# A change to a kernel

A Trainium2 kernel in Tile for eight cores. Each change is traced through the code before it is run; then its result is given, and at the end why.

## The inputs

From the reference program:

~~~python
D_MODEL = 1024
BATCH = 1
SEQ = 2048
DEPTH = 2
GRID_W = 64
CTX_LEN = 256
BRANCH_W = D_MODEL // 4
D_MIX = 4 * BRANCH_W
MLA_V_DIM = 64
MLA_HEADS = BRANCH_W // MLA_V_DIM
MLA_NOPE_DIM = 64
MLA_ROPE_DIM = 32
MLA_QK_DIM = MLA_NOPE_DIM + MLA_ROPE_DIM
MLA_Q_RANK = 192
MLA_KV_RANK = 128
GQA_HEAD_DIM = 64
GQA_HEADS = BRANCH_W // GQA_HEAD_DIM
GQA_KV_HEADS = GQA_HEADS // 2
CHUNK = 128
CM_GROUPS = 4
CM_GDIM = BRANCH_W // CM_GROUPS
FNET_GROUPS = 4
Q_BLOCK = 128
ROPE_THETA = 10000.0
EPS = 1e-6
IN_SPLITS = (
    MLA_Q_RANK, MLA_KV_RANK, MLA_ROPE_DIM, BRANCH_W,
    GQA_HEADS * GQA_HEAD_DIM, GQA_KV_HEADS * GQA_HEAD_DIM, GQA_KV_HEADS * GQA_HEAD_DIM, BRANCH_W,
    BRANCH_W, BRANCH_W, BRANCH_W,
    BRANCH_W, BRANCH_W,
)
IN_WIDTH = sum(IN_SPLITS)
SPLIT_IDX = tuple(sum(IN_SPLITS[: i + 1]) for i in range(len(IN_SPLITS) - 1))
kernel_name = "hybrid_parallel_groups_mla_gqa_gmlp_fnet_dit"
_drawn_inputs = setup_float32
def setup_float32(seed: int = 0) -> dict:
    key = jax.random.key(0)
    ks = jax.random.split(key, 24)
    f32 = jnp.float32
    def nrm(k, shape, scale):
        return jax.random.normal(k, shape, f32) * scale
    def gain(k, shape):
        return 1.0 + 0.02 * jax.random.normal(k, shape, f32)
    L, D = DEPTH, D_MODEL
    return {
        "x": nrm(ks[0], (BATCH, SEQ, D), 1.0),
        "c": nrm(ks[1], (BATCH, D), 1.0),
        "ctx": nrm(ks[2], (BATCH, CTX_LEN, D), 1.0),
        "c_ctx": nrm(ks[3], (D,), 1.0),
        "norm_g": gain(ks[4], (L, D)),
        "w_mod": nrm(ks[5], (L, D, 3 * D), 0.5 * D ** -0.5),
        "b_mod": nrm(ks[6], (L, 3 * D), 0.02),
        "w_in": nrm(ks[7], (L, D, IN_WIDTH), D ** -0.5),
        "mla_q_norm": gain(ks[8], (L, MLA_Q_RANK)),
        "mla_w_uq": nrm(ks[9], (L, MLA_Q_RANK, MLA_HEADS * MLA_QK_DIM), MLA_Q_RANK ** -0.5),
        "mla_kv_norm": gain(ks[10], (L, MLA_KV_RANK)),
        "mla_w_ukv": nrm(ks[11], (L, MLA_KV_RANK, MLA_HEADS * (MLA_NOPE_DIM + MLA_V_DIM)), MLA_KV_RANK ** -0.5),
        "mla_qn": gain(ks[12], (L, MLA_QK_DIM)),
        "mla_kn": gain(ks[13], (L, MLA_QK_DIM)),
        "gqa_qn": gain(ks[14], (L, GQA_HEAD_DIM)),
        "gqa_kn": gain(ks[15], (L, GQA_HEAD_DIM)),
        "cm_ln_g": gain(ks[16], (L, BRANCH_W)),
        "cm_ln_b": nrm(ks[17], (L, BRANCH_W), 0.02),
        "cm_w_s": nrm(ks[18], (L, CM_GROUPS, CHUNK, CHUNK), CHUNK ** -0.5),
        "cm_b_s": gain(ks[19], (L, CM_GROUPS, CHUNK)),
        "fnet_w": nrm(ks[20], (L, BRANCH_W, BRANCH_W), BRANCH_W ** -0.5),
        "w_out": nrm(ks[21], (L, D_MIX, D), D_MIX ** -0.5),
    }
def setup_float32(seed=0):
    import zlib
    import numpy as np
    out = dict(_drawn_inputs(seed))
    spreads = {}
    factors = {'ctx': 8.0,
     'c_ctx': 8.0,
     'norm_g': 7.781,
     'b_mod': 2.866,
     'mla_q_norm': 21.376,
     'mla_w_uq': 5.269,
     'mla_kv_norm': 24.051,
     'mla_qn': 8.0,
     'mla_kn': 8.0,
     'gqa_qn': 8.0,
     'gqa_kn': 8.0,
     'cm_ln_g': 8.0,
     'cm_ln_b': 8.0,
     'cm_b_s': 8.0}
    for name, (base, spread) in spreads.items():
        noise = np.random.default_rng([zlib.crc32(name.encode()), seed]).standard_normal(out[name].shape)
        drawn = base * np.exp(spread * noise) if base else spread * noise
        out[name] = __import__('jax').numpy.asarray(drawn.astype(out[name].dtype))
    for name, factor in factors.items():
        out[name] = (out[name] * factor).astype(out[name].dtype)
    return out
def setup_inputs():
    return {k: jnp.asarray(v).astype(jnp.bfloat16) for k, v in setup_float32(0).items()}
~~~

## The kernel

This version passes the check below. Parts that the changes do not touch are left out, as marked.

~~~python
import contextlib
import numpy as np
import ml_dtypes
import concourse.bass as bass
from concourse import mybir
BF = mybir.dt.bfloat16
F32 = mybir.dt.float32
HF = mybir.dt.float16
ALU = mybir.AluOpType
ACTF = mybir.ActivationFunctionType
AX = mybir.AxisListType
EPS = 1e-6
AXES = ("core_a", "core_b", "hbm")
GRP = [list(range(8))]
NT = 288
VW = 646
# ... lines 17 to 32 left out
def _consts():
    off, parts = {}, []
    pos = 0
    def add(name, a):
# ... lines 37 to 77 left out
    cc = np.kron(np.eye(2), np.cos(ang)) * (0.5 / 8)
# ... lines 79 to 82 left out
def _rope_tabs():
    def tab(d, pos):
# ... lines 85 to 105 left out
def _dft_tabs():
# ... lines 107 to 111 left out
    for r in range(8):
# ... lines 113 to 118 left out
        outc[r, :, :, 0] = np.cos(a).transpose(1, 0, 2) / 16
        outc[r, :, :, 1] = np.sin(a).transpose(1, 0, 2) / 16
    return _bf(out.reshape(8, 128, 8192)), _bf(outc.reshape(8, 128, 128))
def kernel(tc, ins, outs):
    nc = tc.nc
    ins = {k: v[tuple(slice(None) for _ in v.shape)] for k, v in ins.items()}
    cb_np, off, ncb = _consts()
    tm_np, tg_np = _rope_tabs()
    df_np, dfc_np = _dft_tabs()
    cb_d = nc.inline_tensor(cb_np, name="cb")
    tm_d = nc.inline_tensor(tm_np, name="tabm")
# ... lines 130 to 136 stand in the diff
    lnsc_d = nc.inline_tensor(ln_np, name="lnsc")
    def D(t):
        return t[:] if not isinstance(t, bass.AP) else t
    with (
        tc.sbuf_pool(name="cst", bufs=1) as cst,
        tc.psum_pool(name="ps", bufs=1) as ps,
        contextlib.ExitStack() as es,
    ):
        st_es = contextlib.ExitStack()
        st = st_es.enter_context(tc.sbuf_pool(name="st", bufs=1))
        pid = nc.sync.partition_id()
        dma = nc.sync.dma_start
        def A(name="a"):
# ... lines 150 to 166 stand in the diff
        dma(out=vr[38:40, 0:96], in_=ins["mla_qn"][:, :])
        dma(out=vr[40:42, 0:96], in_=ins["mla_kn"][:, :])
# ... lines 169 to 189 stand in the diff
                if nm == "w0":
                    u = cst.tile([128, 2, 384], BF, name=f"wuq_{l}", tag="wuq")
                    dma(out=u[:, 0, :], in_=ins["mla_w_uq"][l, 0:128, :])
                    dma(out=u[0:64, 1, :], in_=ins["mla_w_uq"][l, 128:192, :])
                    W["uq"] = u
# ... lines 195 to 240 stand in the diff
        qm = cst.tile([128, 4, NT], HF, name="qm")
# ... lines 242 to 295 stand in the diff
            for kk in range(2):
                k = 2 * k2 + kk
                for h in range(2):
                    nc.tensor.transpose(out=tpx[:, kk, h * 128 : h * 128 + 128], in_=xin[:, h, k * 128 : k * 128 + 128], identity=ident)
                nc.tensor.transpose(out=tpx[:, kk, 256:288], in_=cin[:, k * 128 : k * 128 + 128], identity=C("ident", 32, 32))
            if k2 % 2:
# ... lines 302 to 329 stand in the diff
            def gcol(i, n=128, lo=0):
                return vc_[lo:n, i : i + 1]
            sm = 96.0 ** -0.5
            sg = 64.0 ** -0.5
# ... lines 334 to 347 stand in the diff
                sq = wk.tile([128, 4, NT], BF, name="sq", tag="sq", bufs=2)
                nc.scalar.activation(sq[:], xT[:, s_, :], ACTF.Square)
                for k in range(4 * q4, 4 * q4 + 4):
                    nc.tensor.matmul(ssx[:, 0:NT], lhsT=ones, rhs=sq[:, k % 4, :], start=k == 0, stop=k == 7)
            rx = wk.tile([128, NT], F32, name="rx", tag="rx", bufs=1)
            nc.scalar.activation(rx[:], ssx[:, 0:NT], ACTF.Ln, bias=EPS, scale=1.0 / 1024)
            nc.scalar.activation(rx[:], rx[:], ACTF.Exp, scale=-0.5)
            hx = wk.tile([128, 8, NT], HF, name="hx", tag="hx", bufs=1)
            for k in range(8):
                tx = wk.tile([128, NT], F32, name="tx", tag="tx", bufs=2)
                nc.vector.tensor_mul(tx[:], xT[:, k, :], rx[:])
                Ax, sx = Amod[:, l, 0, k : k + 1], modc[:, l, k, 0:1]
# ... lines 360 to 368 stand in the diff
            TOK = [(0, 128), (128, 128), (256, 32)]
            pkv = A()
            proj(pkv[:, 0:NT], W["w0"], 192, 128)
            sqkv = wk.tile([128, NT], BF, name="sqkv", tag="sqs")
            nc.scalar.activation(sqkv[:], pkv[:, 0:NT], ACTF.Square)
            pk2 = MM()
            proj(pk2[:, 0:NT], W["w1"], 256, 128)
            pcr = MM()
            proj(pcr[0:64, 512 : 512 + NT], W["w0"], 128, 64)
            proj(pcr[64:96, 512 : 512 + NT], W["w0"], 320, 32)
# ... lines 379 to 390 left out
            nc.vector.tensor_copy(cqs[:, 0, 0:NQ], pcr[:, 0:NQ])
            nc.vector.tensor_copy(cqs[0:64, 1, 0:NQ], pcr[0:64, 512 : 512 + NQ])
            nc.scalar.activation(sqcq[:, 0, 0:NQ], cqs[:, 0, 0:NQ], ACTF.Square)
            nc.scalar.activation(sqcq[0:64, 1, 0:NQ], cqs[0:64, 1, 0:NQ], ACTF.Square)
            def head_norm(groups, rh, n):
                sst = ps.tile([128, 512], F32, name="psv", tag="pv", bufs=1)
                nmm = sum(g["m"] for g in groups)
                i = 0
# ... lines 399 to 435 stand in the diff
                    for j in range(2):
                        h = h0 + j
                        nc.tensor.matmul(p[0:64, j * 512 : j * 512 + NT], lhsT=W["ukv"][:, h * 128 : h * 128 + 64], rhs=ckvn[:], start=True, stop=True)
                        nc.tensor.matmul(p[64:96, j * 512 : j * 512 + NT], lhsT=cb[64:96, off["ident"] + 64 : off["ident"] + 96], rhs=kr[64:96, :], start=True, stop=True)
                    return p[0:96, :].rearrange("p (m t) -> p m t", m=2)[:, :, 0:NT]
# ... lines 441 to 456 stand in the diff
            )
            v1w = W["ukv"][:].rearrange("p (h c) -> p h c", h=4)[:, :, 64:128]
            for ti, (t0, tn) in enumerate(TOK):
                p = A()
                nf = 256
                for k in range(8):
                    nc.tensor.matmul(p[0:tn, 256:384], lhsT=hx[:, k, t0 : t0 + tn], rhs=W["w1"][:, k, 384:512], start=k == 0, stop=k == 7)
                nc.tensor.matmul(p[0:tn, 0:256], lhsT=ckvn[:, t0 : t0 + tn], rhs=v1w, start=True, stop=True)
                dst = xv[:, ti, 0:390] if ti < 2 else xc[:, 0:390]
                nc.vector.tensor_copy(dst.rearrange("p (h c) -> p h c", c=65)[:, :, 0:64], p[0:tn, 0:384].rearrange("p (h c) -> p h c", c=64))
                if ti < 2 or not last:
                    pf = A()
                    for k in range(8):
                        nc.tensor.matmul(pf[0:tn, 0:256], lhsT=hx[:, k, t0 : t0 + tn], rhs=W["w2"][:, k, :], start=k == 0, stop=k == 7)
                    dst = xv[:, ti, 390:646] if ti < 2 else xc[:, 390:646]
# ... lines 472 to 475 left out
            for ti, (t0, tn) in enumerate(TOK):
                if ti == 2 and last:
                    continue
                p = A()
                for k in range(8):
                    nc.tensor.matmul(p[0:tn, 0:256], lhsT=hx[:, k, t0 : t0 + tn], rhs=W["w4"][:, k, 512:768], start=k == 0, stop=k == 7)
                st = wk.tile([128, 6], F32, name="st", tag="st")
                nc.vector.bn_stats(st[0:tn, :], p[0:tn, 0:256])
                nc.vector.bn_aggr(mv[0:tn, ti, :], st[0:tn, :])
                nc.scalar.activation(rs[0:tn, ti : ti + 1], mv[0:tn, ti, 1:2], ACTF.Ln, bias=EPS)
                nc.scalar.activation(rs[0:tn, ti : ti + 1], rs[0:tn, ti : ti + 1], ACTF.Exp, scale=-0.5)
# ... lines 487 to 503 stand in the diff
            for i in range(4):
                nc.gpsimd.dma_start(out=vcx[32 * i : 32 * i + 32, :, :], in_=Call[:].rearrange("p (n i) c -> p n i c", i=4)[:, :, i, :])
            sscq = A()
            nc.tensor.matmul(sscq[:, 0:NQ], lhsT=ones, rhs=sqcq[:, 0, 0:NQ], start=True, stop=False)
            nc.tensor.matmul(sscq[:, 0:NQ], lhsT=C("ones", 128, 64), rhs=sqcq[0:64, 1, 0:NQ], start=False, stop=True)
            rcq = wk.tile([128, NT], F32, name="rcq", tag="rkv", bufs=1)
            nc.scalar.activation(rcq[:, 0:NQ], sscq[:, 0:NQ], ACTF.Ln, bias=EPS, scale=1.0 / 192)
            nc.scalar.activation(rcq[:, 0:NQ], rcq[:, 0:NQ], ACTF.Exp, scale=-0.5)
            cqn = wk.tile([128, 2, NT], HF, name="cqn", tag="cqn", bufs=1)
            nc.vector.scalar_tensor_tensor(out=cqn[:, 0, 0:NQ], in0=cqs[:, 0, 0:NQ], scalar=gcol(34 + l), in1=rcq[:, 0:NQ], op0=ALU.mult, op1=ALU.mult)
# ... lines 514 to 517 left out
            def mk_q1(h0):
                def f():
                    p = MM()
                    for j in range(2):
                        h = h0 + j
                        nc.tensor.matmul(p[0:96, j * 512 : j * 512 + NQ], lhsT=W["uq"][:, 0, h * 96 : h * 96 + 96], rhs=cqn[:, 0, 0:NQ], start=True, stop=False)
                        nc.tensor.matmul(p[0:96, j * 512 : j * 512 + NQ], lhsT=W["uq"][0:64, 1, h * 96 : h * 96 + 96], rhs=cqn[0:64, 1, 0:NQ], start=False, stop=True)
                    return p[0:96, :].rearrange("p (m t) -> p m t", m=2)[:, :, 0:NQ]
                return f
            def mk_q2():
                p = MM()
                for j in range(2):
                    proj(p[:, j * 512 : j * 512 + NQ], W["w1"], 128 * j, 128, NQ)
# ... lines 531 to 547 stand in the diff
            )
            G = wk.tile([128, 8, NT], BF, name="G", tag="G", bufs=1)
            uT = wk.tile([128, 2, NT], BF, name="uT", tag="uT", bufs=1)
            for gi, (wn, c0) in enumerate((("w3", 0), ("w4", 0), ("w4", 768), ("w5", 0))):
                for j in range(2):
                    p = A()
                    proj(p[:, 0:NQ], W[wn], c0 + 128 * j, 128, NQ)
                    th = wk.tile([128, NT], BF, name="th", tag="us")
                    nc.scalar.activation(th[:, 0:NQ], p[:, 0:NQ], ACTF.Tanh, scale=0.5)
                    nc.vector.scalar_tensor_tensor(out=G[:, 2 * gi + j, 0:NQ], in0=th[:, 0:NQ], scalar=1.0, in1=p[:, 0:NQ], op0=ALU.add, op1=ALU.mult)
            for j in range(2):
                p = A()
# ... lines 560 to 565 stand in the diff
                    for gg in range(2):
                        g = 2 * j + gg
                        o = p[64 * gg : 64 * gg + 64, half * 128 : half * 128 + 128]
                        nc.tensor.matmul(o, lhsT=vn[:, half, g * 64 : g * 64 + 64], rhs=wsT[:, l * 4 + g, :], start=True, stop=False)
# ... lines 570 to 576 stand in the diff
                nc.tensor.matmul(p[:, 0:256], lhsT=C("cc", 128), rhs=W["fw"][:, i, :], start=True, stop=True)
                nc.tensor.matmul(p[:, 256:512], lhsT=C("sc", 128), rhs=W["fw"][:, i, :], start=True, stop=True)
                nc.vector.tensor_copy(M12[:, i, :, :], p[:].rearrange("p (a c) -> p a c", a=2))
            def vx(kt):
                R, half = kt // 2, kt % 2
                return Vall[:, R, half * VW : half * VW + VW]
            def kvh(h):
                return h if h < 4 else 4 + (h - 4) // 2
            def k_pass2(h, kt):
                if kt < 16:
                    R, half = kt // 2, kt % 2
# ... lines 588 to 599 left out
            att = wk.tile([128, 2, 512], BF, name="att", tag="att", bufs=1)
            def p1(h, c):
# ... lines 602 to 610 left out
                else:
# ... lines 612 to 615 left out
                    P = 96 if h < 4 else 64
                    nc.vector.tensor_reduce(nmz[:, 2 * (h // 4) + h % 2, :, P], mx[:], axis=AX.X, op=ALU.max, negate=True)
            def row(h):
                q, P = qa(h)
# ... lines 620 to 623 left out
            def p2(h, c):
                q, _ = qa(h)
                m = 4 if c < 4 else 2
                pt = wk.tile([128, 4, 256], BF, name="pt", tag="pt", bufs=4)
# ... lines 628 to 632 left out
            def pv(h, c):
                pt = pts.pop((h, c))
# ... lines 635 to 681 left out
            if not last:
                for hb in range(2):
                    p = A()
                    for i in range(4):
                        h = 4 * hb + i
                        q, P = qa(h)
                        nc.tensor.matmul(p[32 * i : 32 * i + 32, 0:256], lhsT=q[:, 256:288], rhs=Kc[:, kvh(h), :], start=True, stop=True)
                    nm = wk.tile([128, 1], HF, name="nmc", tag="nm")
                    nc.vector.tensor_reduce(nm[:], p[:, 0:256], axis=AX.X, op=ALU.max, negate=True)
                    rowp = A()
                    P = 96 if hb == 0 else 64
                    nc.tensor.matmul(rowp[P : P + 1, 0:128], lhsT=nm[:], rhs=ident, start=True, stop=True)
                    dst = (qm if hb == 0 else qg)[P : P + 1, :, 256:288]
                    nc.vector.tensor_copy(dst, rowp[P : P + 1, 0:128].rearrange("p (h t) -> p h t", h=4))
                p = A()
                for h in range(8):
                    q, P = qa(h)
# ... lines 699 to 715 left out
                for i in range(4):
                    nc.tensor.transpose(out=tpc[:, i, :], in_=attc[:, i * 128 : i * 128 + 128], identity=C("ident", 32, 32))
                nc.vector.tensor_mul(yT[:, 0:4, 256:288], tpc[:], G[:, 0:4, 256:288])
                for j in range(2):
                    p = A()
                    for gg in range(2):
                        g = 2 * j + gg
                        o = p[64 * gg : 64 * gg + 64, 0:32]
                        for n in range(2):
                            nc.tensor.matmul(o, lhsT=vcx[:, n, VW + g * 64 : VW + 64 + g * 64], rhs=wsTn[:, n, g, :], start=n == 0, stop=False)
# ... lines 726 to 732 stand in the diff
                    for kt in range(2):
                        nc.tensor.matmul(p[:, 0:64], lhsT=vcx[:, kt, 390 + ct * 128 : 518 + ct * 128], rhs=dfc[:, kt, :], start=kt == 0, stop=kt == 1)
                    nc.vector.tensor_copy(ABc[:, ct, :], p[:, 0:64])
                for j in range(2):
                    p = A()
# ... lines 738 to 745 left out
            if last:
                xo = wk.tile([128, 8, 256], BF, name="xo", tag="hx", bufs=1)
            for d in range(8):
                p = A()
                for k in range(8):
                    nc.tensor.matmul(p[:, 0:NQ], lhsT=wo[:, k, d * 128 : d * 128 + 128], rhs=yT[:, k, 0:NQ], start=k == 0, stop=k == 7)
                gtx = modc[:, l, 16 + d, 0:1]
                dst = xo[:, d, :] if last else xT[:, d, 0:256]
                nc.vector.scalar_tensor_tensor(out=dst, in0=p[:, 0:256], scalar=gtx, in1=xT[:, d, 0:256], op0=ALU.mult, op1=ALU.add)
                if not last:
# ... lines 756 to 762 stand in the diff
            tpo = ps.tile([128, 8, 128], BF, name="pso", tag="a", bufs=3)
            for d in range(8):
                nc.tensor.transpose(out=tpo[:, d, :], in_=xo[:, d, h * 128 : h * 128 + 128], identity=ident)
            nc.vector.tensor_copy(xtm[:, h, :], tpo[:].rearrange("p a b -> p (a b)"))
        ov = outs[0][0].rearrange("(r h p) d -> p r h d", r=8, h=2)
        oall = [cst.tile([128, 8, 1024], BF, name="oall0", tag="Kall"), cst.tile([128, 8, 1024], BF, name="oall1", tag="Vall")]
        with tc.collective(replica_groups=GRP, shared_outs=[o[:] for o in oall], sems=2) as cc:
            for h in range(2):
                inc = cc.remote_dma_broadcast_einops(oall[h][:], xtm[:, h, :], remote_sem=cc.sems[h], repeat="R p f -> S p R f")
                cc.wait_inc(cc.sems[h], inc, acquire=[oall[h][:]])
# ... lines 773 to 775 left out
~~~

## The check

Each version is built for the chip and then run in the instruction-level simulator with its race detector on. The run must end, and the outputs must be finite and agree with the reference within bounds. A version can fail by a data race, a semaphore race, a deadlock, NaN or inf, wrong values, a read of memory that it has not written, or a refusal by the build. The simulator fills memory that was never written with NaN and refuses most reads of bytes that still belong to an earlier tile. Tile gives a tile its slot at its first write; tiles of one tag take their slots in the order in which the code first writes them, while other ready work may be reordered; a deadlock over slots is found when the kernel is built.

## Change 1, to the kernel above

~~~diff
--- before.py
+++ after.py
@@ -130,7 +130,10 @@
     tg_d = nc.inline_tensor(tg_np, name="tabg")
     df_d = nc.inline_tensor(df_np, name="dftx")
     dfc_d = nc.inline_tensor(dfc_np, name="dftc")
-    idf_d = nc.inline_tensor(np.eye(4, dtype=np.float32), name="idf")
+    idf_d = nc.inline_tensor(np.eye(48, dtype=np.float32), name="idf")
+    ki_np = np.zeros((32, 8, 6, NT), np.float16)
+    ki_np[0, :, 0:4] = 1
+    ki_d = nc.inline_tensor(ki_np.reshape(32, 8 * 6 * NT), name="kinit")
     ln_np = np.zeros((8, 1), np.float32)
     ln_np[:4] = 1 / 96.0
     ln_np[4:] = 1 / 64.0
@@ -150,17 +153,27 @@
             return ps.tile([128, 512], F32, name="psa", tag="a", bufs=3)
         def MM():
             return ps.tile([128, 1024], F32, name="psm", tag="mm", bufs=2)
-        vr = st.tile([64, 128], BF, name="vr")
-        nc.vector.memset(vr[:], 0.0)
-        dma(out=vr[0:8, :], in_=ins["c"].rearrange("o (k p) -> (o k) p", p=128))
-        dma(out=vr[8:16, :], in_=ins["c_ctx"].rearrange("(k p) -> k p", p=128))
+        def after(ins_, prev, sync=True):
+            cl = mybir.DependencyClass.Sync if sync else mybir.DependencyClass.NoSync
+            tc.add_manual_dep(ins_.ins, prev.ins.name, mybir.DependencyInfo(cl, mybir.DependencyReason.DATA), reason="order")
+        vc0 = st.tile([16, 128], BF, name="vc0")
+        dma(out=vc0[0:8, :], in_=ins["c"].rearrange("o (k p) -> (o k) p", p=128))
+        dma(out=vc0[8:16, :], in_=ins["c_ctx"].rearrange("(k p) -> k p", p=128))
         cb = cst.tile([128, ncb], BF, name="cbs")
         dma(out=cb[:], in_=cb_d[:])
+        wm = cst.tile([128, 2, 8, 384], BF, name="wm", tag="Vall")
+        dma(out=wm[:, 0], in_=ins["w_mod"][0].rearrange("(k p) c -> p k c", p=128))
+        bm = st.tile([2, 2, 384], BF, name="bm")
+        dma(out=bm[:], in_=ins["b_mod"].partition_broadcast(2))
         xin = st.tile([128, 2, 1024], BF, name="xin")
         dma(out=xin[:], in_=ins["x"][0].rearrange("(h p) d -> p h d", p=128))
         cin = st.tile([32, 1024], BF, name="cin")
         dma(out=cin[:], in_=ins["ctx"][0])
+        vr = st.tile([64, 128], BF, name="vr")
+        nc.vector.memset(vr[:], 0.0)
         dma(out=vr[16:32, :], in_=ins["norm_g"].rearrange("l (k p) -> (l k) p", p=128))
+        idf = st.tile([48, 48], F32, name="idfs")
+        dma(out=idf[:], in_=idf_d[:])
         dma(out=vr[32:34, :], in_=ins["mla_kv_norm"][:, :])
         dma(out=vr[34:36, :], in_=ins["mla_q_norm"][:, 0:128])
         dma(out=vr[36:38, 0:64], in_=ins["mla_q_norm"][:, 128:192])
@@ -169,21 +182,12 @@
         for o in (0, 64):
             dma(out=vr[42:44, o : o + 64], in_=ins["gqa_qn"][:, :])
             dma(out=vr[44:46, o : o + 64], in_=ins["gqa_kn"][:, :])
-        idf = st.tile([4, 4], F32, name="idfs")
-        dma(out=idf[:], in_=idf_d[:])
-        bm = st.tile([2, 2, 384], BF, name="bm")
-        dma(out=bm[:], in_=ins["b_mod"].partition_broadcast(2))
-        wm = []
-        for l in range(2):
-            w = st.tile([128, 8, 384], BF, name=f"wm{l}")
-            dma(out=w[:], in_=ins["w_mod"][l].rearrange("(k p) c -> p k c", p=128))
-            wm.append(w)
         lnsc = cst.tile([8, 1], F32, name="lnscs")
         dma(out=lnsc[:], in_=lnsc_d[:])
         WG = {"w0": (0, 352), "w1": (608, 512), "w2": (2144, 256), "w3": (352, 256), "w4": (1120, 1024), "w5": (2400, 256)}
-        def load_w(l):
-            W = {}
-            for nm, (c0, n) in WG.items():
+        def load_w(l, names, W):
+            for nm in names:
+                c0, n = WG[nm]
                 w = cst.tile([128, 8, n], BF, name=f"{nm}_{l}", tag=nm)
                 dma(out=w[:], in_=ins["w_in"][l, :, c0 : c0 + n].rearrange("(k p) c -> p k c", p=128))
                 W[nm] = w
@@ -195,46 +199,26 @@
                     u = cst.tile([128, 512], BF, name=f"wukv_{l}", tag="wukv")
                     dma(out=u[:], in_=ins["mla_w_ukv"][l])
                     W["ukv"] = u
+        def load_fw(l, W):
             fw = cst.tile([128, 2, 256], BF, name=f"fw_{l}", tag="fw")
             dma(out=fw[:], in_=ins["fnet_w"][l].rearrange("(k p) c -> p k c", p=128))
             W["fw"] = fw
-            return W
         def load_wo(l):
             wo = cst.tile([128, 8, 1024], BF, name=f"wo_{l}", tag="w4")
             dma(out=wo[:], in_=ins["w_out"][l].rearrange("(k p) c -> p k c", p=128))
             return wo
-        W0 = load_w(0)
-        tabm = cst.tile([96, 2, NT], F32, name="tabms")
-        dma(out=tabm[:], in_=tm_d[bass.ds(pid, 1), :, :].rearrange("o p (a t) -> (o p) a t", a=2))
-        tabg = cst.tile([128, 2, NT], F32, name="tabgs")
-        dma(out=tabg[:], in_=tg_d[bass.ds(pid, 1), :, :].rearrange("o p (a t) -> (o p) a t", a=2))
-        cws = st.tile([128, 8, 128], BF, name="cws")
-        dma(out=cws[:], in_=ins["cm_w_s"].rearrange("l g p q -> p (l g) q"))
-        p0 = (pid % 4) * 32
-        cwc = st.tile([32, 4, 128], BF, name="cwc")
-        dma(out=cwc[:], in_=ins["cm_w_s"][0, :, bass.ds(p0, 32), :].rearrange("g p q -> p g q"))
-        cbs = cst.tile([1, 8, 128], BF, name="cbsr")
-        dma(out=cbs[:], in_=ins["cm_b_s"].rearrange("l g p -> (l g p)").unsqueeze(0).rearrange("o (a p) -> o a p", p=128))
-        cbc = cst.tile([1, 4, 32], BF, name="cbcr")
-        dma(out=cbc[:], in_=ins["cm_b_s"][0:1, :, bass.ds(p0, 32)])
-        lng = cst.tile([128, 2, 256], BF, name="lng")
-        dma(out=lng[:], in_=ins["cm_ln_g"].partition_broadcast(128))
-        lnb = cst.tile([128, 2, 256], BF, name="lnb")
-        dma(out=lnb[:], in_=ins["cm_ln_b"].partition_broadcast(128))
         def load_dfx(i):
             t = cst.tile([128, 4, 512], BF, name="dfxs", tag="dfx", bufs=2)
             dma(out=t[:], in_=df_d[bass.ds(pid, 1), :, i * 2048 : i * 2048 + 2048].rearrange("o p (a t) -> (o p) a t", a=4))
             return t
-        dfc = cst.tile([128, 2, 64], BF, name="dfcs")
-        dma(out=dfc[:], in_=dfc_d[bass.ds(pid, 1), :, :].rearrange("o p (a t) -> (o p) a t", a=2))
         def C(nm, n, p=128, p_lo=0):
             return cb[p_lo:p, off[nm] : off[nm] + n]
         ident = C("ident", 128)
         ones = C("ones", 128)
         nc.scalar.preload_act_table_set("natural_log_exp_and_others")
         Kall = cst.tile([128, 8, 6, NT], HF, name="Kall", tag="Kall")
-        Vall = cst.tile([128, 8, 2 * VW], BF, name="Vall", tag="Vall")
         Call = nc.dram_tensor("Call", [32, 8, VW + 256], BF, kind="Internal")
+        Modd = [nc.dram_tensor(f"Modd{l}", [2, 8, 384], F32, kind="Internal") for l in range(2)]
         xk = cst.tile([96, 6, NT], HF, name="xk")
         xv = cst.tile([128, 2, VW], BF, name="xv")
         xc = cst.tile([32, VW + 256], BF, name="xc")
@@ -242,54 +226,75 @@
         qg = cst.tile([128, 4, NT], HF, name="qg")
         nmz = cst.tile([128, 4, 2, 128], HF, name="nmz")
         rhl = [cst.tile([64, NT], BF, name=f"rhl{i}") for i in range(2)]
-        modall = st.tile([2, 8, 2, 384], F32, name="modall")
         nc.gpsimd.memset(rhl[0][:], 0.0)
         nc.gpsimd.memset(rhl[1][:], 0.0)
         nc.gpsimd.memset(xk[64:96, 4:6, :], 0.0)
         nc.gpsimd.memset(xk[64:65, 4:6, :], 1.0)
-        nc.vector.memset(Kall[96:128, :, :, :], 0.0)
-        nc.vector.memset(Kall[96:97, :, 0:4, :], 1.0)
-        nc.vector.memset(xv[:], 2.0)
-        nc.vector.memset(xc[:], 2.0)
-        nc.vector.memset(qm[96:128, :, :], 0.0)
-        nc.vector.memset(qg[64:128, :, :], 0.0)
-        nc.vector.memset(nmz[:], 0.0)
+        nc.gpsimd.memset(xv[:, :, 0:390].rearrange("p a (h c) -> p a h c", c=65)[:, :, :, 64:65], 2.0)
+        nc.gpsimd.memset(xc[:, 0:390].rearrange("p (h c) -> p h c", c=65)[:, :, 64:65], 2.0)
+        nc.gpsimd.memset(qm[96:128, :, :], 0.0)
+        nc.gpsimd.memset(qg[64:128, :, :], 0.0)
+        nc.gpsimd.memset(nmz[:], 0.0)
         cps = ps.tile([128, 1024], BF, name="psb", tag="a", bufs=3)
-        nc.tensor.transpose(out=cps[:, 0:64], in_=vr[:, :], identity=C("ident", 64, 64))
-        vc_ = cst.tile([128, 64], F32, name="vcols")
-        nc.vector.tensor_copy(vc_[:], cps[:, 0:64])
+        nc.tensor.transpose(out=cps[:, 0:16], in_=vc0[:, :], identity=C("ident", 16, 16))
+        vcc = st.tile([128, 16], F32, name="vcc")
+        nc.vector.tensor_copy(vcc[:], cps[:, 0:16])
         ce = st.tile([128, 16], F32, name="ce")
-        nc.scalar.activation(ce[:], vc_[:, 0:16], ACTF.Exp, scale=-1.0)
+        nc.scalar.activation(ce[:], vcc[:], ACTF.Exp, scale=-1.0)
         nc.vector.tensor_scalar_add(ce[:], ce[:], 1.0)
         nc.vector.reciprocal(ce[:], ce[:])
         cs = st.tile([128, 2, 8], HF, name="cs")
-        nc.vector.tensor_mul(cs[:].rearrange("p a k -> p (a k)"), ce[:], vc_[:, 0:16])
-        mods = st.tile([2, 2, 384], F32, name="mods")
-        for l in range(2):
+        nc.vector.tensor_mul(cs[:].rearrange("p a k -> p (a k)"), ce[:], vcc[:])
+        mods = cst.tile([2, 2, 384], F32, name="mods")
+        modc = cst.tile([128, 2, 24, 2], F32, name="modc")
+        Amod = cst.tile([128, 2, 2, 8], F32, name="Amod")
+        vc_ = cst.tile([128, 64], F32, name="vcols")
+        def mod_vec(l):
             mp = A()
             for k in range(8):
-                nc.tensor.matmul(mp[0:2, 0:384], lhsT=cs[:, :, k], rhs=wm[l][:, k, :], start=k == 0, stop=k == 7)
-            nc.vector.tensor_add(mods[:, l, :], mp[0:2, 0:384], bm[:, l, :])
-        with tc.collective(replica_groups=GRP, shared_outs=[modall[:]], sems=1) as cc:
-            (recv,) = cc.sems
-            inc = cc.remote_dma_broadcast_einops(
-                modall[:].rearrange("p r l c -> p r (l c)"), mods[:].rearrange("p l c -> p (l c)"), remote_sem=recv, repeat="R p f -> S p R f"
-            )
-            cc.wait_inc(recv, inc, acquire=[modall[:]])
-        modc = cst.tile([128, 2, 24, 2], F32, name="modc")
-        tp = A()
-        for l in range(2):
-            for R in range(8):
-                for j in range(3):
-                    o = ((l * 8 + R) * 3 + j) * 2
-                    nc.tensor.transpose(out=tp[:, o : o + 2], in_=modall[:, R, l, j * 128 : j * 128 + 128], identity=idf[0:2, 0:2])
-        nc.vector.tensor_copy(modc[:].rearrange("p a b c -> p (a b c)"), tp[:, 0:96])
-        Amod = cst.tile([128, 2, 2, 8], F32, name="Amod")
-        for l in range(2):
+                nc.tensor.matmul(mp[0:2, 0:384], lhsT=cs[:, :, k], rhs=wm[:, l, k, :], start=k == 0, stop=k == 7)
+            return nc.vector.tensor_add(mods[:, l, :], mp[0:2, 0:384], bm[:, l, :])
+        def mod_send(l):
+            with tc.collective(replica_groups=GRP, shared_outs=[Modd[l][:]], sems=1) as cc:
+                (recv,) = cc.sems
+                inc = cc.remote_dma_broadcast_einops(Modd[l][:], mods[:, l, :], remote_sem=recv, repeat="R p f -> S p R f")
+                cc.wait_inc(recv, inc, acquire=[Modd[l][:]])
+        def mod_cols(l, pool):
+            mrow = pool.tile([48, 128], F32, name=f"mrow{l}", tag="mrow")
+            nc.scalar.dma_start(out=mrow[:], in_=Modd[l][:].rearrange("c r (j p) -> (c r j) p", p=128))
+            tp = A()
+            nc.tensor.transpose(out=tp[:, 0:48], in_=mrow[:], identity=idf[:])
+            nc.vector.tensor_copy(modc[:, l].rearrange("p j c -> p c j"), tp[:, 0:48].rearrange("p (c j) -> p c j", c=2))
             for cnd in range(2):
                 nc.vector.scalar_tensor_tensor(
                     out=Amod[:, l, cnd, :], in0=modc[:, l, 8:16, cnd], scalar=1.0, in1=vc_[:, 16 + 8 * l : 24 + 8 * l], op0=ALU.add, op1=ALU.mult
                 )
+        m0 = mod_vec(0)
+        mod_send(0)
+        W0, mix = {}, {}
+        load_w(0, ["w0"], W0)
+        hold = dma(out=wm[:, 1], in_=ins["w_mod"][1].rearrange("(k p) c -> p k c", p=128))
+        after(hold, m0)
+        load_w(0, ["w1"], W0)
+        tabg = cst.tile([128, 2, NT], F32, name="tabgs")
+        dma(out=tabg[:], in_=tg_d[bass.ds(pid, 1), :, :].rearrange("o p (a t) -> (o p) a t", a=2))
+        tabm = cst.tile([96, 2, NT], F32, name="tabms")
+        dma(out=tabm[:], in_=tm_d[bass.ds(pid, 1), :, :].rearrange("o p (a t) -> (o p) a t", a=2))
+        load_w(0, ["w2", "w4"], W0)
+        lng = cst.tile([128, 2, 256], BF, name="lng")
+        dma(out=lng[:], in_=ins["cm_ln_g"].partition_broadcast(128))
+        lnb = cst.tile([128, 2, 256], BF, name="lnb")
+        dma(out=lnb[:], in_=ins["cm_ln_b"].partition_broadcast(128))
+        dma(out=Kall[96:128].rearrange("p r h t -> p (r h t)"), in_=ki_d[:])
+        p0 = (pid % 4) * 32
+        cbs = cst.tile([1, 8, 128], BF, name="cbsr")
+        dma(out=cbs[:], in_=ins["cm_b_s"].rearrange("l g p -> (l g p)").unsqueeze(0).rearrange("o (a p) -> o a p", p=128))
+        cbc = cst.tile([1, 4, 32], BF, name="cbcr")
+        dma(out=cbc[:], in_=ins["cm_b_s"][0:1, :, bass.ds(p0, 32)])
+        load_w(0, ["w3", "w5"], W0)
+        load_fw(0, W0)
+        dfc = cst.tile([128, 2, 64], BF, name="dfcs")
+        dma(out=dfc[:], in_=dfc_d[bass.ds(pid, 1), :, :].rearrange("o p (a t) -> (o p) a t", a=2))
         xT = cst.tile([128, 8, NT], F32, name="xT")
         for k2 in range(4):
             tpx = ps.tile([128, 2, 512], BF, name="psb2", tag="a", bufs=3)
@@ -302,28 +307,40 @@
                 nc.scalar.copy(xT[:, 2 * k2 : 2 * k2 + 2, :], tpx[:, :, 0:NT])
             else:
                 nc.vector.tensor_copy(xT[:, 2 * k2 : 2 * k2 + 2, :], tpx[:, :, 0:NT])
-        wsT = cst.tile([128, 8, 128], BF, name="wsT")
-        for g2 in range(2):
-            tpw = ps.tile([128, 4, 128], BF, name="psb3", tag="a", bufs=3)
-            for g in range(4):
-                nc.tensor.transpose(out=tpw[:, g, :], in_=cws[:, g2 * 4 + g, :], identity=ident)
-            nc.vector.tensor_copy(wsT[:, g2 * 4 : g2 * 4 + 4, :], tpw[:])
-        wsTc = st.tile([128, 4, 32], BF, name="wsTc")
-        tpw = ps.tile([128, 4, 32], BF, name="psb4", tag="a", bufs=3)
-        for g in range(4):
-            nc.tensor.transpose(out=tpw[:, g, :], in_=cwc[:, g, :], identity=C("ident", 32, 32))
-        nc.vector.tensor_copy(wsTc[:], tpw[:])
-        hot_np = np.zeros((8, 128, 2), np.float32)
-        for r in range(8):
-            hot_np[r, :, r // 4] = 1
-        hot_d = nc.inline_tensor(hot_np, name="hot")
-        hot = st.tile([128, 2], F32, name="hots")
-        dma(out=hot[:], in_=hot_d[bass.ds(pid, 1), :, :].rearrange("o p a -> (o p) a"))
-        wsTn = cst.tile([128, 2, 4, 32], BF, name="wsTn")
-        for n in range(2):
-            nc.vector.tensor_scalar(wsTn[:, n, :, :], wsTc[:], hot[:, n : n + 1], None, op0=ALU.mult)
+        cps = ps.tile([128, 1024], BF, name="psb", tag="a", bufs=3)
+        nc.tensor.transpose(out=cps[:, 0:64], in_=vr[:, :], identity=C("ident", 64, 64))
+        nc.vector.tensor_copy(vc_[:], cps[:, 0:64])
+        mod_cols(0, st)
+        mod_vec(1)
+        Vall = cst.tile([128, 8, 2 * VW], BF, name="Vall", tag="Vall")
         st_es.close()
         wk = es.enter_context(tc.sbuf_pool(name="wk", bufs=2, reuse_waits="tile"))
+        cws = wk.tile([128, 8, 128], BF, name="cws", tag="t10", bufs=1)
+        dma(out=cws[:], in_=ins["cm_w_s"].rearrange("l g p q -> p (l g) q"))
+        cwc = wk.tile([32, 4, 128], BF, name="cwc", tag="att", bufs=1)
+        dma(out=cwc[:], in_=ins["cm_w_s"][0, :, bass.ds(p0, 32), :].rearrange("g p q -> p g q"))
+        def token_mix():
+            wsT = cst.tile([128, 8, 128], BF, name="wsT")
+            for g2 in range(2):
+                tpw = ps.tile([128, 4, 128], BF, name="psb3", tag="a", bufs=3)
+                for g in range(4):
+                    nc.tensor.transpose(out=tpw[:, g, :], in_=cws[:, g2 * 4 + g, :], identity=ident)
+                nc.vector.tensor_copy(wsT[:, g2 * 4 : g2 * 4 + 4, :], tpw[:])
+            wsTc = wk.tile([128, 4, 32], BF, name="wsTc", bufs=1)
+            tpw = ps.tile([128, 4, 32], BF, name="psb4", tag="a", bufs=3)
+            for g in range(4):
+                nc.tensor.transpose(out=tpw[:, g, :], in_=cwc[:, g, :], identity=C("ident", 32, 32))
+            nc.vector.tensor_copy(wsTc[:], tpw[:])
+            hot_np = np.zeros((8, 128, 2), np.float32)
+            for r in range(8):
+                hot_np[r, :, r // 4] = 1
+            hot_d = nc.inline_tensor(hot_np, name="hot")
+            hot = wk.tile([128, 2], F32, name="hots", bufs=1)
+            dma(out=hot[:], in_=hot_d[bass.ds(pid, 1), :, :].rearrange("o p a -> (o p) a"))
+            wsTn = cst.tile([128, 2, 4, 32], BF, name="wsTn")
+            for n in range(2):
+                nc.vector.tensor_scalar(wsTn[:, n, :, :], wsTc[:], hot[:, n : n + 1], None, op0=ALU.mult)
+            return wsT, wsTn
         def layer(l, W):
             last = l == 1
             NQ = 256 if last else NT
@@ -334,14 +351,6 @@
             gq = cst.tile([128, 2], F32, name=f"gq{l}", tag="gq")
             nc.vector.tensor_scalar_mul(gq[:, 0:1], gcol(38 + l), sm)
             nc.vector.tensor_scalar_mul(gq[:, 1:2], gcol(42 + l), sg)
-            rq1 = cst.tile([96, 96], HF, name=f"rq1{l}", tag="rq1")
-            rk1 = cst.tile([96, 96], HF, name=f"rk1{l}", tag="rk1")
-            rq2 = cst.tile([128, 128], HF, name=f"rq2{l}", tag="rq2")
-            rk2 = cst.tile([128, 128], HF, name=f"rk2{l}", tag="rk2")
-            nc.vector.tensor_scalar(rk1[:], C("rtm", 96, 96), gcol(40 + l, 96), None, op0=ALU.mult)
-            nc.vector.tensor_scalar(rk2[:], C("rtg", 128), gcol(44 + l), None, op0=ALU.mult)
-            nc.vector.tensor_scalar(rq1[:], C("rtm", 96, 96), gq[0:96, 0:1], None, op0=ALU.mult)
-            nc.vector.tensor_scalar(rq2[:], C("rtg", 128), gq[:, 1:2], None, op0=ALU.mult)
             ssx = A()
             for q4 in range(2):
                 s_ = slice(4 * q4, 4 * q4 + 4)
@@ -360,9 +369,10 @@
                 Ac, sc_ = Amod[:, l, 1, k : k + 1], modc[:, l, k, 1:2]
                 if k % 2:
                     nc.scalar.activation(hx[:, k, 0:256], tx[:, 0:256], ACTF.Identity, bias=sx, scale=Ax)
+                    nc.scalar.activation(hx[:, k, 256:288], tx[:, 256:288], ACTF.Identity, bias=sc_, scale=Ac)
                 else:
                     nc.vector.tensor_scalar(hx[:, k, 0:256], tx[:, 0:256], Ax, sx, op0=ALU.mult, op1=ALU.add)
-                nc.gpsimd.tensor_scalar(hx[:, k, 256:288], tx[:, 256:288], Ac, sc_, op0=ALU.mult, op1=ALU.add)
+                    nc.vector.tensor_scalar(hx[:, k, 256:288], tx[:, 256:288], Ac, sc_, op0=ALU.mult, op1=ALU.add)
             def proj(dst, w, c0, M, n=NT):
                 for k in range(8):
                     nc.tensor.matmul(dst, lhsT=w[:, k, c0 : c0 + M], rhs=hx[:, k, 0:n], start=k == 0, stop=k == 7)
@@ -399,37 +409,37 @@
                 for gi, g in enumerate(groups):
                     P, m = g["P"], g["m"]
                     s = g["make"]()
-                    t1 = wk.tile([P, m, NT], F32, name="t1", tag=f"t1{gi}", bufs=1)
-                    qb = wk.tile([P, m, NT], HF, name="qb", tag=f"qb{gi}", bufs=1)
+                    tab = wk.tile([P, 2, m, NT], HF, name="tab", tag="pt", bufs=4)
+                    ta, tb = tab[:, 0], tab[:, 1]
                     sq_ = wk.tile([P, m, NT], BF, name="sqh", tag="sq", bufs=2)
-                    nc.scalar.copy(qb[:, :, 0:n], s)
                     nc.scalar.activation(sq_[:, :, 0:n], s, ACTF.Square)
-                    nc.vector.scalar_tensor_tensor(out=t1[:, :, 0:n], in0=s, scalar=g["cos"], in1=g["tab"][:, 0, 0:n].unsqueeze(1).broadcast_to([P, m, n]), op0=ALU.mult, op1=ALU.mult)
+                    nc.vector.scalar_tensor_tensor(out=ta[:, :, 0:n], in0=s, scalar=g["cos"], in1=g["tab"][:, 0, 0:n].unsqueeze(1).broadcast_to([P, m, n]), op0=ALU.mult, op1=ALU.mult)
+                    nc.vector.scalar_tensor_tensor(out=tb[:, :, 0:n], in0=s, scalar=g["cos"], in1=g["tab"][:, 1, 0:n].unsqueeze(1).broadcast_to([P, m, n]), op0=ALU.mult, op1=ALU.mult)
                     for j in range(m):
                         kk = g["kind"] + j
                         sel = C("sel96", 32, 96)[:, kk * 8 : kk * 8 + 8] if P == 96 else C("sel128", 16)[:, kk * 8 : kk * 8 + 8]
                         nc.tensor.matmul(sst[0:8, 0:n], lhsT=sel, rhs=sq_[:, j, 0:n], start=i == 0, stop=i == nmm - 1)
                         i += 1
-                    g["t1"], g["qb"] = t1, qb
+                    g["ta"], g["tb"] = ta, tb
                 rf = wk.tile([8, NT], F32, name="rf", tag="rf", bufs=1)
                 nc.scalar.activation(rf[:, 0:n], sst[0:8, 0:n], ACTF.Ln, bias=EPS, scale=lnsc[:, 0:1])
                 nc.scalar.activation(rf[:, 0:n], rf[:, 0:n], ACTF.Exp, scale=-0.5)
                 nc.vector.tensor_copy(rh[0:8, 0:n], rf[:, 0:n])
                 nc.vector.tensor_sub(rh[32:40, 0:n], rf[:, 0:n], rh[0:8, 0:n])
                 for gi, g in enumerate(groups):
-                    P, m, t1, qb = g["P"], g["m"], g["t1"], g["qb"]
-                    rot = MM()[0:P, :].rearrange("p (m t) -> p m t", m=2)
-                    for j in range(m):
-                        nc.tensor.matmul(rot[:, j, 0:n], lhsT=g["rt"], rhs=qb[:, j, 0:n], start=True, stop=True)
-                    t2 = wk.tile([P, m, NT], F32, name="t2", tag="t2", bufs=1)
-                    nc.vector.tensor_mul(t2[:, :, 0:n], rot[:, 0:m, 0:n], g["tab"][:, 1, 0:n].unsqueeze(1).broadcast_to([P, m, n]))
-                    nc.gpsimd.tensor_add(t1[:, :, 0:n], t1[:, :, 0:n], t2[:, :, 0:n])
+                    P, m, ta, tb = g["P"], g["m"], g["ta"], g["tb"]
                     rr = MM()[0:P, :].rearrange("p (m t) -> p m t", m=2)
                     for j in range(m):
                         kk = g["kind"] + j
                         bs = C("bsel96", 384, 64)[:, kk * 96 : kk * 96 + 96] if P == 96 else C("bsel128", 256, 64)[:, kk * 128 : kk * 128 + 128]
                         nc.tensor.matmul(rr[:, j, 0:n], lhsT=bs, rhs=rh[:, 0:n], start=True, stop=True)
-                    g["out"](t1, rr)
+                    rs_ = wk.tile([P, m, NT], F32, name="rs_", tag="rs_", bufs=2)
+                    nc.scalar.copy(rs_[:, :, 0:n], rr[:, 0:m, 0:n])
+                    rot = MM()[0:P, :].rearrange("p (m t) -> p m t", m=2)
+                    for j in range(m):
+                        nc.tensor.matmul(rot[:, j, 0:n], lhsT=C("ident", P, P), rhs=ta[:, j, 0:n], start=True, stop=False)
+                        nc.tensor.matmul(rot[:, j, 0:n], lhsT=g["rt"], rhs=tb[:, j, 0:n], start=False, stop=True)
+                    g["out"](rot[:, 0:m, 0:n], rs_[:, :, 0:n])
             def mk_k1(h0):
                 def f():
                     p = MM()
@@ -441,16 +451,16 @@
                 return f
             def out_k1(h0):
                 def f(t1, rr):
-                    nc.vector.tensor_mul(xk[:, h0 : h0 + 2, :], t1[:], rr[:, :, 0:NT])
+                    nc.vector.tensor_mul(xk[:, h0 : h0 + 2, :], t1, rr)
                 return f
             def out_k2(t1, rr):
-                nc.vector.tensor_mul(xk[0:64, 4, :], t1[0:64, 0, :], rr[0:64, 0, 0:NT])
-                nc.vector.tensor_mul(xk[0:64, 5, :], t1[64:128, 0, :], rr[64:128, 0, 0:NT])
+                nc.vector.tensor_mul(xk[0:64, 4, :], t1[0:64, 0, :], rr[0:64, 0, :])
+                nc.vector.tensor_mul(xk[0:64, 5, :], t1[64:128, 0, :], rr[64:128, 0, :])
             head_norm(
                 [
-                    dict(make=lambda: pk2[:].rearrange("p (m t) -> p m t", m=2)[:, 0:1, 0:NT], P=128, m=1, kind=0, rt=rk2[:], cos=gcol(44 + l), tab=tabg, out=out_k2),
-                    dict(make=mk_k1(0), P=96, m=2, kind=0, rt=rk1[:], cos=gcol(40 + l, 96), tab=tabm, out=out_k1(0)),
-                    dict(make=mk_k1(2), P=96, m=2, kind=2, rt=rk1[:], cos=gcol(40 + l, 96), tab=tabm, out=out_k1(2)),
+                    dict(make=lambda: pk2[:].rearrange("p (m t) -> p m t", m=2)[:, 0:1, 0:NT], P=128, m=1, kind=0, rt=C("rtg", 128), cos=gcol(44 + l), tab=tabg, out=out_k2),
+                    dict(make=mk_k1(0), P=96, m=2, kind=0, rt=C("rtm", 96, 96), cos=gcol(40 + l, 96), tab=tabm, out=out_k1(0)),
+                    dict(make=mk_k1(2), P=96, m=2, kind=2, rt=C("rtm", 96, 96), cos=gcol(40 + l, 96), tab=tabm, out=out_k1(2)),
                 ],
                 rhl[0],
                 NT,
@@ -487,17 +497,19 @@
                 z = wk.tile([128, 256], BF, name="z", tag="z")
                 nc.vector.tensor_scalar(z[0:tn, :], p[0:tn, 0:256], mv[0:tn, ti, 0:1], rs[0:tn, ti : ti + 1], op0=ALU.subtract, op1=ALU.mult)
                 dst = vn[:, ti, :] if ti < 2 else xc[:, VW : VW + 256]
-                nc.gpsimd.tensor_mul(z[0:tn, :], z[0:tn, :], lng[0:tn, l, :])
-                nc.gpsimd.tensor_add(dst, z[0:tn, :], lnb[0:tn, l, :])
+                nc.vector.tensor_mul(z[0:tn, :], z[0:tn, :], lng[0:tn, l, :])
+                nc.vector.tensor_add(dst, z[0:tn, :], lnb[0:tn, l, :])
             sh_outs = [Kall[0:96].rearrange("p r h t -> p r (h t)"), Vall[:], Call[:]]
             with tc.collective(replica_groups=GRP, shared_outs=[Kall[:], Vall[:], Call[:]], sems=3) as cc:
-                for src, dst, sem, acq in (
-                    (xk[:].rearrange("p h t -> p (h t)"), sh_outs[0], cc.sems[0], Kall[:]),
-                    (xv[:].rearrange("p h t -> p (h t)"), sh_outs[1], cc.sems[1], Vall[:]),
-                    (xc[:], sh_outs[2], cc.sems[2], Call[:]),
+                incs = []
+                for src, dst, sem in (
+                    (xk[:].rearrange("p h t -> p (h t)"), sh_outs[0], cc.sems[0]),
+                    (xv[:].rearrange("p h t -> p (h t)"), sh_outs[1], cc.sems[1]),
+                    (xc[:], sh_outs[2], cc.sems[2]),
                 ):
-                    inc = cc.remote_dma_broadcast_einops(dst, src, remote_sem=sem, repeat="R p f -> S p R f")
-                    cc.wait_inc(sem, inc, acquire=[acq])
+                    incs.append(cc.remote_dma_broadcast_einops(dst, src, remote_sem=sem, repeat="R p f -> S p R f"))
+                for sem, inc, acq in zip(cc.sems, incs, (Kall, Vall, Call)):
+                    cc.wait_inc(sem, inc, acquire=[acq[:]])
             Kc = wk.tile([128, 6, 256], HF, name="Kc", tag="Kc", bufs=1)
             nc.gpsimd.tensor_copy(Kc[:].rearrange("p h (r t) -> p h r t", r=8), Kall[:, :, :, 256:288].rearrange("p r h t -> p h r t"))
             vcx = wk.tile([128, 2, VW + 256], BF, name="vcx", tag="vcx", bufs=1)
@@ -531,17 +543,17 @@
                 return p[:].rearrange("p (m t) -> p m t", m=2)[:, :, 0:NQ]
             def out_q1(h0):
                 def f(t1, rr):
-                    nc.vector.tensor_mul(qm[0:96, h0 : h0 + 2, 0:NQ], t1[:, :, 0:NQ], rr[:, :, 0:NQ])
+                    nc.vector.tensor_mul(qm[0:96, h0 : h0 + 2, 0:NQ], t1, rr)
                 return f
             def out_q2(t1, rr):
                 qv = qg[0:64].rearrange("p (a b) t -> p a b t", b=2)
-                nc.vector.tensor_mul(qv[:, :, 0, 0:NQ], t1[0:64, :, 0:NQ], rr[0:64, :, 0:NQ])
-                nc.vector.tensor_mul(qv[:, :, 1, 0:NQ], t1[64:128, :, 0:NQ], rr[64:128, :, 0:NQ])
+                nc.vector.tensor_mul(qv[:, :, 0, 0:NQ], t1[0:64], rr[0:64])
+                nc.vector.tensor_mul(qv[:, :, 1, 0:NQ], t1[64:128], rr[64:128])
             head_norm(
                 [
-                    dict(make=mk_q1(0), P=96, m=2, kind=0, rt=rq1[:], cos=gq[0:96, 0:1], tab=tabm, out=out_q1(0)),
-                    dict(make=mk_q1(2), P=96, m=2, kind=2, rt=rq1[:], cos=gq[0:96, 0:1], tab=tabm, out=out_q1(2)),
-                    dict(make=mk_q2, P=128, m=2, kind=0, rt=rq2[:], cos=gq[:, 1:2], tab=tabg, out=out_q2),
+                    dict(make=mk_q1(0), P=96, m=2, kind=0, rt=C("rtm", 96, 96), cos=gq[0:96, 0:1], tab=tabm, out=out_q1(0)),
+                    dict(make=mk_q1(2), P=96, m=2, kind=2, rt=C("rtm", 96, 96), cos=gq[0:96, 0:1], tab=tabm, out=out_q1(2)),
+                    dict(make=mk_q2, P=128, m=2, kind=0, rt=C("rtg", 128), cos=gq[:, 1:2], tab=tabg, out=out_q2),
                 ],
                 rhl[1],
                 NQ,
@@ -560,6 +572,9 @@
                 proj(p[:, 0:NQ], W["w4"], 256 + 128 * j, 128, NQ)
                 nc.scalar.copy(uT[:, j, 0:NQ], p[:, 0:NQ])
             yT = wk.tile([128, 8, NT], BF, name="yT", tag="yT", bufs=1)
+            if not last:
+                mix["w"] = token_mix()
+            wsT, wsTn = mix["w"]
             for j in range(2):
                 p = A()
                 for half in range(2):
@@ -570,7 +585,7 @@
                         nc.tensor.matmul(o, lhsT=C("ones", 64, 1), rhs=cbs[:, l * 4 + g, :], start=False, stop=True)
                 us = wk.tile([128, NT], BF, name="us", tag="us")
                 nc.vector.scalar_tensor_tensor(out=us[:, 0:256], in0=p[:, 0:256], scalar=0.5, in1=uT[:, j, 0:256], op0=ALU.mult, op1=ALU.mult)
-                nc.gpsimd.tensor_mul(yT[:, 4 + j, 0:256], us[:, 0:256], G[:, 4 + j, 0:256])
+                nc.vector.tensor_mul(yT[:, 4 + j, 0:256], us[:, 0:256], G[:, 4 + j, 0:256])
             M12 = wk.tile([128, 2, 2, 256], BF, name="M12", tag="t11", bufs=1)
             for i in range(2):
                 p = A()
@@ -726,7 +741,7 @@
                         nc.tensor.matmul(o, lhsT=C("ones", 64, 1), rhs=cbc[:, g, :], start=False, stop=True)
                     us = wk.tile([128, NT], BF, name="us", tag="us")
                     nc.vector.scalar_tensor_tensor(out=us[:, 0:32], in0=p[:, 0:32], scalar=0.5, in1=uT[:, j, 256:288], op0=ALU.mult, op1=ALU.mult)
-                    nc.gpsimd.tensor_mul(yT[:, 4 + j, 256:288], us[:, 0:32], G[:, 4 + j, 256:288])
+                    nc.vector.tensor_mul(yT[:, 4 + j, 256:288], us[:, 0:32], G[:, 4 + j, 256:288])
                 ABc = wk.tile([128, 2, 64], BF, name="ABc", tag="ABc", bufs=1)
                 for ct in range(2):
                     p = A()
@@ -756,7 +771,11 @@
                     nc.vector.scalar_tensor_tensor(out=xT[:, d, 256:288], in0=p[:, 256:288], scalar=modc[:, l, 16 + d, 1:2], in1=xT[:, d, 256:288], op0=ALU.mult, op1=ALU.add)
             return xo
         layer(0, W0)
-        W1 = load_w(1)
+        mod_send(1)
+        mod_cols(1, wk)
+        W1 = {}
+        load_w(1, list(WG), W1)
+        load_fw(1, W1)
         xo = layer(1, W1)
         xtm = wk.tile([128, 2, 1024], BF, name="xtm", tag="G", bufs=1)
         for h in range(2):
~~~

### Trace

1. Hunks in order.
- `idf_d` becomes `np.eye(48)`. `ki_d` is a new constant of [32, 13824] fp16.
- Prologue: `after` is new. `vc0` splits off `vr`. `wm` becomes one `cst` tile under tag `Vall`. `bm` and `idf` move up and stay in `st`.
- `load_w` takes names, and `load_fw` is split off. Table loads move, and `Modd` DRAM replaces `modall`.
- The memsets go to GpSimd, with narrower ones for `xv` and `xc`. `Kall` rows 96 to 127 come by DMA.
- `mod_vec`, `mod_send` and `mod_cols` are new. `mods` moves to `cst`.
- The token-mix transposes move into `token_mix`, on `wk` tags `t10` and `att`.
- The rope scaling tiles go. `hx` context columns move off GpSimd. `head_norm` uses `tab` (tag `pt`), `rs_` and an accumulated `rot`.
- Several GpSimd multiplies go to VectorE. All three broadcasts are issued before the waits.
- After layer 0: `mod_send(1)`, `mod_cols(1, wk)`, then the layer 1 loads.

2. `vc0` has 16 rows, filled by `vc0[0:8]` and `vc0[8:16]`, and is transposed with a 16 by 16 identity into `cps[:, 0:16]`. `vcc` covers those 16 columns, so nothing unwritten is read. `vr` is still memset whole before its row DMAs. Its transpose fills `vc_` before `mod_cols(0, st)` reads `vc_[:, 16:24]`.

3. Does `wm` under `Vall` collide with `Vall`? `wm` is 2·8·384·2 = 12288 bytes and `Vall` is 8·1292·2 = 20672. The slot is sized to the larger. The last readers of `wm` are the matmuls of `mod_vec(1)`, traced before `Vall` is first written by the layer 0 broadcast. The second half arrives by `hold`, which `after(hold, m0)` orders; `m0` needs only `wm[:, 0]`, `cs` and `bm[:, 0]`. If the edge holds as written, `hold` waits for `m0`, and so for the inputs queued earlier that `m0` needs. No cycle arises.

4. Do the narrower memsets leave holes? In `xv`, columns 64, 129, up to 389 get 2.0. The V copy writes 0:64 of each of six 65-wide heads, and the `pf` path targets 390:646. `xc` is the same, plus `VW : VW + 256` by the layer norm. In layer 1 the fnet columns of `xc` keep layer 0 data, which is written memory. `ki_np[0, :, 0:4] = 1` reproduces the old ones row for heads 0 to 3 of all eight ranks and zeros elsewhere.

5. Index check on the modulation. `Modd` is [2, 8, 384], and `"c r (j p) -> (c r j) p"` gives 48 rows of 128. Row c·24 + r·3 + j becomes column c·24 + 3r + j. The copy puts that at `modc[:, l, 3r + j, c]`. The old offset ((l·8+R)·3+j)·2 + c names the same element. The 48 by 48 identity fits. `mods[:, 1]` is written by `mod_vec(1)` before `mod_send(1)`, and `mods` lives in `cst`, so its lifetime is covered.

6. Rope. Previously the gain sat in the rotation matrix and sin was applied after. Now `tb` carries gain and sin, and `g["rt"]` rotates it. This agrees when both members of a rotated pair share one sin; the table body is left out. `rot[:, j]` starts with the identity matmul and stops with `rt`, each j in its own 2 KiB bank (j·512 fp32 columns). `rr` is copied to `rs_` on ScalarE, so each final multiply has one PSUM input, within the limit for VectorE on the Trainium skill's PSUM page. A `tab` is 2·2·288·2 = 2304 bytes with four slots, and three groups are alive at once. `MM` has two slots: `rr` ends at its copy and `rot` at the output multiply.

7. Broadcast waits: `incs[i]` pairs with `cc.sems[i]` by `zip`, and each destination has its own semaphore. `cws` (tag `t10`) and `cwc` (tag `att`) are read in `token_mix`, before the tile `att` is made. The 8-bank PSUM layout is unchanged in its tags.

8. Which tiles does code after `st_es.close()` still use? `mod_cols(1, wk)` runs after `layer(0, W0)`. It touches `mrow` (`wk`), `Modd` (DRAM), `tp` (`ps`), `modc`, `Amod` and `vc_` (`cst`), and `identity=idf[:]`. The last was made by `idf = st.tile([48, 48], F32, name="idfs")`. So `st` is closed between `mod_cols(0, st)` and this read. In the earlier version every transpose with `idf` stood before `st_es.close()`.

9. Are the bytes of `idf` reused? `wk` opens immediately after the close with `reuse_waits="tile"`, so its slots take the space of `st` and wait tile by tile. If `st` is laid out in the order of its tiles, then `vc0` 256, `bm` 1536, `xin` 4096, `cin` 2048 and `vr` 256 put `idf` near byte 8192, 192 bytes wide. The printed `wk` tiles are far larger: `hx` 4608, `tab` 4·2304, `G` 4608, `yT` 4608 and `vcx` 2·902·2 = 3608. Some `wk` tile written in layer 0 very probably covers `idf`.

10. What does that give? A tile's release depends on all its accessors, and the last accessor of `idf` is the layer 1 transpose. A `wk` tile over those bytes must wait for that release before its first write in layer 0. The transpose writes `tp = A()`, tag `a`, three slots, first written in code order, so it comes after every tag `a` tile of layer 0. Those include `pkv`, the `p` tiles and the output projections, which need `hx`, `yT` and other `wk` tiles. The chain closes: `wk` tile waits for `idf`, `idf` waits for the transpose, and the transpose waits for layer 0 tiles that need the `wk` tile.

11. An alternative: if the release is fixed at the close, the late read finds bytes of a `wk` tile, which the simulator refuses. Which one occurs depends on how the builder treats an access traced after the close; the printed lines do not show it. Neither route ends in a pass unless `idf` lies outside every tile of `wk`.

12. Weighing. The dominant fault is the use of `idf` from the closed pool `st` in `mod_cols(1, wk)`. The forecast is a slot cycle found when the kernel is built, since releases wait for all accessors and tag order holds the transpose behind layer 0. A refused read of foreign bytes is the second possibility. The other hunks closed, apart from table bodies and a space total that cannot be formed from the printed lines.

Verdict before the run: it deadlocks (chance of passing: 6 in 100).

### Result

The version deadlocked.

~~~text
concourse.bass_interp.DeadlockException: Deadlock detected!
Tile gq1_2028 (needed by I-2029, InstTensorScalarPtr from kernel.py::352) is waiting for a slot of tag 'gq' of pool 'cst' (bufs=1); all of that tag's slots are held by gq0_279.
Tile wo_0_1908 (needed by I-1909, InstDMACopy from kernel.py::208) is waiting for a slot of tag 'w4' of pool 'cst' (bufs=1); all of that tag's slots are held by w4_0_198.
Tile w0_1_2009 (needed by I-2010, InstDMACopy from kernel.py::192) is waiting for a slot of tag 'w0' of pool 'cst' (bufs=1); all of that tag's slots are held by w0_0_182.
Tile wuq_1_2011 (needed by I-2012, InstDMACopy from kernel.py::196) is waiting for a slot of tag 'wuq' of pool 'cst' (bufs=1); all of that tag's slots are held by wuq_0_184.
Tile wukv_1_2014 (needed by I-2015, InstDMACopy from kernel.py::200) is waiting for a slot of tag 'wukv' of pool 'cst' (bufs=1); all of that tag's slots are held by wukv_0_187.
Tile w1_1_2016 (needed by I-2017, InstDMACopy from kernel.py::192) is waiting for a slot of tag 'w1' of pool 'cst' (bufs=1); all of that tag's slots are held by w1_0_190.
Tile w2_1_2018 (needed by I-2019, InstDMACopy from kernel.py::192) is waiting for a slot of tag 'w2' of pool 'cst' (bufs=1); all of that tag's slots are held by w2_0_196.
Tile w3_1_2020 (needed by I-2021, InstDMACopy from kernel.py::192) is waiting for a slot of tag 'w3' of pool 'cst' (bufs=1); all of that tag's slots are held by w3_0_209.
Tile w5_1_2024 (needed by I-2025, InstDMACopy from kernel.py::192) is waiting for a slot of tag 'w5' of pool 'cst' (bufs=1); all of that tag's slots are held by w5_0_211.
Tile fw_1_2026 (needed by I-2027, InstDMACopy from kernel.py::204) is waiting for a slot of tag 'fw' of pool 'cst' (bufs=1); all of that tag's slots are held by fw_0_213.
If the tiles on a line above must be live at the same time, raise bufs= for their tag or give some of them another tag.
[cut]
~~~

## Trying a fix

Steps 8 to 10 found it. `gq1_2028` and `wo_0_1908` find `gq0_279` and `w4_0_198` still held because layer 0 is stuck, likely on `wk` bytes under `idf`; the cut message omits that link. `idf` must outlive `st`; no other `st` tile is used late.

~~~diff
--- before.py
+++ after.py
@@ -173,5 +173,5 @@
         nc.vector.memset(vr[:], 0.0)
         dma(out=vr[16:32, :], in_=ins["norm_g"].rearrange("l (k p) -> (l k) p", p=128))
-        idf = st.tile([48, 48], F32, name="idfs")
+        idf = cst.tile([48, 48], F32, name="idfs")
         dma(out=idf[:], in_=idf_d[:])
         dma(out=vr[32:34, :], in_=ins["mla_kv_norm"][:, :])
~~~

With `idf` in `cst`, no `wk` tile waits for the layer 1 transpose, so layer 0 can finish and release its weight slots. The tile adds 192 bytes per partition to `cst`, which should fit. The remaining risk is a hidden fault: another user of tag `t10` in a left-out line, the new rope order, or the second modulation broadcast. These weigh less than the closed cycle. Chance of passing: 82 in 100.

The patched version passed the check.

The run confirms that keeping `idf` in `cst` ends the deadlock, and that the moved lines, the new rope order and the space total pass the check together; no hunk was tested alone, and the patched version was not run on a chip. It cures the fault and adds no order. It gives up only 192 bytes per partition of `cst` after `st` closes. Which `wk` tile was blocked stays unprinted.

## Why change 1 failed

The rule that decides the case is that a tile's release depends on all its accessors, and that tiles of a pool opened over those bytes wait for the release. It comes from Tile's dependency tracking. In the kernel before the change every `idf` transpose stood before `st_es.close()`, so nothing in layer 0 could be needed for the release of `idf`.

On a chip. The build stops while the instructions are being ordered, so no program exists and nothing reaches a chip.

The trace in hindsight. The forecast was right. Step 8 decided it, by asking which tiles are used after `st_es.close()`; step 10 drew the full cycle. The recount agrees: 256 + 1536 + 4096 + 2048 + 256 = 8192 for the supposed place of `idf`, 4·48 = 192 for its width, 8·288·2 = 4608 for `hx`, 2·902·2 = 3608 for `vcx`.

Step 9's placement and overlap were a guess, and no run prints them; that moving `idf` alone ends the deadlock bears out only that something in the cycle waited for its release. The result settles step 11's doubt in favour of a slot cycle over a refused read. The patched version also answers, for the check, step 6's left-out rope tables and step 12's unformed space total.

To carry over. When a change moves a computation past the closing of a pool, list every tile the moved code reads or writes, helper operands such as an identity included, and check whether each lives in a pool still open there; a late accessor delays the release that the next pool's tiles over those bytes wait for, and it closes a cycle when that accessor is itself ordered behind work that needs those tiles.
